# A change to a kernel

A Trainium2 kernel in raw Bass. Each change is traced through the code before it is run; then its result is given, and at the end why.

## The inputs

From the reference program:

~~~python
D_MODEL = 1024
BATCH = 1
SEQ = 1024
DEPTH = 2
N_META = 16
N_A_LAYERS = DEPTH // 2
N_B_LAYERS = DEPTH - N_A_LAYERS
POOL_WINDOWS = (2, 4, 8, 16)
N_POOL_GROUPS = len(POOL_WINDOWS)
POOL_GROUP_DIM = D_MODEL // N_POOL_GROUPS
HEAD_DIM = 64
N_Q_HEADS = D_MODEL // HEAD_DIM
N_KV_HEADS = max(1, N_Q_HEADS // 8)
GROUP = N_Q_HEADS // N_KV_HEADS
ATTN_DIM = N_Q_HEADS * HEAD_DIM
KV_DIM = N_KV_HEADS * HEAD_DIM
WINDOW = 128
BLOCK = 128
N_BUCKETS = 32
MAX_DISTANCE = 128
D_FF = (((8 * D_MODEL + 2) // 3 + 255) // 256) * 256
EPS = 1e-6
PAD_FRONT = (-N_META) % BLOCK
DEPTH_2 = 1
D_MIX = D_MODEL
D_A = D_MIX // 2
D_B = D_MIX - D_A
HEAD_A = 64
G_A = D_A // HEAD_A
HEAD_B = 64
H_B = D_B // HEAD_B
CHUNK = 128
DECAY_RANK = 64
ICLR_RANK = 64
LN_EPS = 1e-5
GN_EPS = 64e-5
ALPHA = (2 * DEPTH_2) ** 0.25
BETA = (8 * DEPTH_2) ** -0.25
N_COLS_A = 3 * D_A
N_COLS_B = 4 * D_B + DECAY_RANK + ICLR_RANK
N_COLS = N_COLS_A + N_COLS_B
_drawn_inputs = setup_inputs
def setup_inputs(seed=0):
    out = dict(first_inputs(seed))
    for name, value in second_inputs(seed + 1).items():
        if name != "x":
            out[name + "_2"] = value
    return out
def setup_inputs(seed=0):
    import zlib
    import numpy as np
    out = dict(_drawn_inputs(seed))
    spreads = {}
    factors = {'b_k': 24.984,
     'b_q': 3.522,
     'sinks': 8.0,
     'ln_v_g_2': 6.254,
     'ln_v_b_2': 28.554,
     'w_up_2': 4.854,
     'k_k_2': 25.876,
     'gn_g_2': 8.0,
     'gn_b_2': 42.921,
     'ln_b_2': 2.858,
     'b_spatial_2': 3.606}
    for name, (base, spread) in spreads.items():
        noise = np.random.default_rng([zlib.crc32(name.encode()), seed]).standard_normal(out[name].shape)
        drawn = base * np.exp(spread * noise) if base else spread * noise
        out[name] = __import__('jax').numpy.asarray(drawn.astype(out[name].dtype))
    for name, factor in factors.items():
        out[name] = (out[name] * factor).astype(out[name].dtype)
    return out
~~~

## The kernel

This version passes the check below. Parts that the changes do not touch are left out, as marked.

~~~python
import concourse.bass as bass
from concourse import mybir
from contextlib import ExitStack, contextmanager
from itertools import count, groupby
f32 = mybir.dt.float32
f32r = mybir.dt.float32r
ALU = mybir.AluOpType
ACT = mybir.ActivationFunctionType
P = 128
D = 1024
KC = D // P
SEQ = 1024
META = 16
NT = SEQ // P
TOK = META + SEQ
# ... lines 16 to 21 left out
HD = 64
PAD = P - META
# ... lines 24 to 33 left out
C_HOT = C_MPREV + 4 * META
# ... lines 35 to 39 left out
C_IND = C_CAUS + P
C_BACK = C_IND + 4 * 8
C_TRIX64 = C_BACK + 4 * P
# ... lines 43 to 51 left out
DA = 512
GA = DA // HD
COLS_A = 3 * DA
NB = 17
# ... lines 56 to 123 left out
class Builder:
    def __init__(self, nc, ctx, ins, out):
        self.nc, self.ctx, self.ins, self.out = nc, ctx, ins, out
        self.eps = self.sb(ctx, "eps", [P, 1])
        self.ident = self.sb(ctx, "identity", [P, P])
# ... lines 129 to 136 left out
        self.Y = self.sb(ctx, "Y", [P, NT + 1, D])
# ... lines 138 to 145 left out
    def sb(self, ctx, name, shape, dt=f32, side="left"):
        return ctx.enter_context(self.nc.sbuf_tensor(name, shape, dt, side=side))
    def ps(self, ctx, name, shape, dt=f32):
        return ctx.enter_context(self.nc.psum_tensor(name, shape, dt))
    def sem(self, ctx, name):
        handle = ctx.enter_context(self.nc.semaphore(name))
        self.scopes[-1].append(handle)
        return handle
    @contextmanager
    def stage(self, within=False):
        with ExitStack() as ctx:
            self.scopes.append([])
            yield ctx
            used = self.scopes.pop()
            if within:
                self.scopes[-1].extend(used)
            elif used:
                nums = sorted({handle.num for handle in used})
                runs = [list(run) for _, run in groupby(nums, key=lambda n, i=count(): n - next(i))]
                with self.nc.Block() as block:
                    @block.gpsimd
                    def _(pool):
                        for run in runs:
                            pool.sem_clear(range(run[0], run[-1] + 1))
    def alloc_x(self, ctx, name, tokens, side="left"):
# ... lines 171 to 173 left out
        self.XH = self.sb(ctx, name + "XH", [P, KC, tokens], f32r, side)
        self.XL = self.sb(ctx, name + "XL", [P, KC, tokens], f32r, side)
# ... lines 176 to 182 left out
def pool_stage(b, fetch, residual, store, post_gain, pre_gain, bias):
    nc, ins = b.nc, b.ins
# ... lines 185 to 188 left out
    with b.stage() as ctx:
        cst = b.sb(ctx, "pool_constants", [P, C_HOT])
# ... lines 191 to 196 left out
        scale = b.sb(ctx, "pool_scale_rows", [P, D])
# ... lines 198 to 206 left out
        tp = b.ps(ctx, "pool_tp", [P, KC, P])
# ... lines 208 to 214 left out
        def cols(t):
            return slice(TILES_META[t][0], TILES_META[t][0] + TILES_META[t][1])
        def placed(x, t):
            if t == 0:
                return x.rearrange("p k (i w) -> p k i w", i=2)[:, :, :, 0:META // 2]
            at = P * (t - 1) + (META // 2 if t <= 4 else META)
# ... lines 221 to 229 left out
        with nc.Block() as block:
# ... lines 231 to 263 left out
            def _(pool):
                pool.memset(b.eps[:, :], EPS).then_inc(s["eps"], 1)
                pool.wait_ge(s["eps"], 1)
                bias.gpsimd(pool)
                pool.wait_ge(s["bands"], 16)
                for t in range(N):
                    pool.wait_ge(s["rs"], t + 1)
                    if t >= 3:
                        pool.wait_ge(s["pt"], t - 1)
                    src = cst[0:rows(t), C_BAND:C_MBAND] if t else cst[0:META, C_MBAND:C_HOT]
                    pool.tensor_scalar(bs[0:rows(t), t % 3, 0:src.shape[1]], src, st[0:rows(t), 2, t:t + 1], None, ALU.mult).then_inc(s["bs"], 1)
# ... lines 275 to 312 left out
            def _(dve):
# ... lines 314 to 316 left out
                def low(t):
                    if 0 <= t < N:
                        dve.wait_ge(s["xh"], t + 1)
                        dve.tensor_tensor(placed(b.XL, t), gathered(turned(t), t), placed(b.XH, t).bitcast(f32), ALU.subtract).then_inc(s["xl"], 1)
# ... lines 321 to 422 left out
class Tail:
    STEPS = 5
    def __init__(self, b, ctx, name, tiles, residual, store, post_gain, pre_gain=None, modulate=None, cols=None,
                 ready=None, junk=None, tp=None, sole=False, loads=2, slots=2, lag_2=2, lag_h=3, lag_l=None):
# ... lines 427 to 430 left out
        self.cols = cols or (lambda t: slice(tiles[t][0], tiles[t][0] + tiles[t][1]))
# ... lines 432 to 438 left out
        self.scale = b.sb(ctx, name + "scale", [P, KC]) if modulate else None
# ... lines 440 to 442 left out
        self.tp = tp if tp is not None else b.ps(ctx, name + "tp", [P, slots, KC, P])
# ... lines 444 to 507 left out
        s, st, Y = self.s, self.st, self.b.Y
# ... lines 509 to 528 left out
    def scalar_high(self, act, t):
        s = self.s
        if 0 <= t < self.N:
# ... lines 532 to 536 left out
            for i, f in enumerate(self._halves(t)):
                act.wait_ge(s["tp"], t + i + 1)
                if self.modulate:
                    for k in range(f.start, f.stop):
# ... lines 541 to 544 left out
                        act.activation(self.xn[:, t % 2, P * k:P * (k + 1)], self.tp[:, t % self.slots, k, 0:r], ACT.Identity,
                                       bias=self.shift[:, k:k + 1], scale=self.scale[:, k:k + 1]).then_inc(s["xf"], 1)
# ... lines 547 to 564 left out
        s, st, Y = self.s, self.st, self.b.Y
# ... lines 566 to 587 left out
        s, st, Y, xn = self.s, self.st, self.b.Y, self.xn
# ... lines 589 to 636 left out
def strassen_ffn(b, fetch, name, layer, off, NS, make_tail, first_gain):
    nc, ins = b.nc, b.ins
# ... lines 639 to 650 left out
    with b.stage() as ctx:
        ps = b.ps(ctx, name + "ps", [P, 8, 512])
# ... lines 653 to 669 left out
        Y = b.Y[:, :, :].rearrange("p t d -> p (t d)")
# ... lines 671 to 673 left out
        raw, low, high = (rawE_plain[:, :, :], rawO), (lowE[:, :, :], lowO), (highE[:, :, :], highO)
# ... lines 675 to 678 left out
        def cache(j):
            x, at = (xh_flat, j) if j < in_h else (xl_flat, j - in_h)
# ... lines 681 to 694 left out
        tp = ps[:, bank_b[0]:bank_b[0] + 4].rearrange("p (s c) (f t) -> p s (c f) t", s=2, t=P)
# ... lines 696 to 802 left out
        with nc.Block() as block:
# ... lines 804 to 946 left out
            def _(pool):
                if off:
                    def gather(par, i, h_at, used):
                        pool.wait_ge(s["h"], h_at)
                        pool.wait_ge(s["meta"], used)
                        pool.tensor_copy(mt[:, par, META // 2 * i:META // 2 * (i + 1)], tm[:, par, 1 + i, 0, 0:META // 2]).then_inc(s["mt"], 1)
                    for q in range(2):
                        for i in range(2):
                            pool.wait_ge(s["h"], 2 * q + i + 1)
                            pool.tensor_copy(mt[:, q, META // 2 * i:META // 2 * (i + 1)], tm[:, 0, 1 + i, 0, 0:META // 2]).then_inc(s["mt"], 1)
                    def pair(m):
                        for par in range(2):
                            for i in range(2):
                                gather(par, i, 4 * m + 2 * par + i + 5, m + 2)
                    for m in range(N // 2):
                        pair(m)
# ... lines 963 to 1127 left out
            def _(dve):
# ... lines 1129 to 1163 left out
                    dve.tensor_tensor(sx[:, n, 1], sx_plain[:, n, 1], sx[:, n, 0].bitcast(f32), ALU.subtract).then_inc(s["sl"], 1)
# ... lines 1165 to 1182 left out
                def at(m, par):
# ... lines 1184 to 1252 left out
                    dve.tensor_tensor(quarter(b.XL, 0, 1), s2, quarter(b.XH, 0, 1).bitcast(f32), ALU.subtract).then_inc(s["sl"], 1)
# ... lines 1254 to 1351 left out
            def _(pe):
# ... lines 1353 to 1366 left out
                def meta_down(par, strip, first):
                    for x in range(2):
                        at = 32 * (strip + x)
# ... lines 1370 to 1453 left out
                def emptied(p, t):
                    if p == "P2" and off and t >= 2:
                        pe.wait_ge(s["c"], 3 * N)
                    if p == "P1":
                        pe.wait_ge(s["c"], 3 * N)
                        pe.wait_ge(s["g2"], N)
                        if off:
                            pe.wait_ge(s["mout"], 2)
                    if p in ("P5", "P3", "P7"):
                        pe.wait_ge(s["ev"], {"P5": 0, "P3": 4, "P7": 8}[p] + t + 1)
                    if p in ("P6", "P4"):
                        pe.wait_ge(s["acc"], {"P6": 0, "P4": 8}[p] + t + 1)
# ... lines 1466 to 1474 left out
                for n in range(LAST):
# ... lines 1476 to 1497 left out
                    if off and n == 7:
                        pe.wait_ge(s["strips"], 4)
                        for y in range(2):
                            if y:
                                pe.wait_ge(s["msum"], 2)
                            for x in range(2):
                                at = slice(32 * x + 64 * y, 32 * x + 64 * y + META)
# ... lines 1505 to 1529 left out
def project_features(b, fetch, name, chunks, small, evac_act, evac_dve=None, raws=3, guests=(), banks=4, within=False, ready_split=False):
    M = len(chunks)
    units = [(m, n, c0, w) for m in range(M) for n, (c0, w) in enumerate(chunks[m][1])]
# ... lines 1533 to 1535 left out
    for m, (_, _, gain) in enumerate(chunks):
# ... lines 1537 to 1561 left out
            def _(sp):
                for i in range(2, PIECES):
                    sp.dma_start(pieces[i], chunks[0][0][:, pair(i)]).then_inc(s_piece[i], 16)
                for dst, src in small:
                    sp.dma_start(dst, src).then_inc(s["small"], 16)
                for m in range(M):
                    if m >= raws:
                        sp.wait_ge(s["lo"], ready(m - raws))
                    if m:
                        sp.dma_start(raw[:, m % raws], chunks[m][0]).then_inc(s[f"r{m % raws}"], 16)
                    for guest in guests:
                        guest.sync(sp, m)
                fetch(sp)
                for guest in guests:
                    guest.sync(sp, M)
            @block.gpsimd
            def _(pool):
                for guest in guests:
                    guest.gpsimd(pool)
# ... lines 1581 to 1653 left out
            def _(pe):
                done = s["dve"] if evac_dve else s["act"]
                for m in range(M):
                    for guest in guests:
                        guest.tensor(pe, m)
                    if m:
                        pe.wait_ge(s["lo"], ready(m))
                    for us in ([of[0]] if m == 0 else [[u] for u in of[m]]):
                        for k in range(KC):
                            if m == 0 and k % 2 == 0 and k // 2 >= BEGIN:
                                pe.wait_ge(s["lo"], k // 2 - BEGIN + 1)
                            wh, wl = wH[:, m % 2, k], wL[:, m % 2, k]
                            if m == 0 and k // 2 < BEGIN:
                                wh, wl = (x[:, P * k:P * (k + 1)] for x in (b.first_high, b.first_low))
                            for u in us:
                                _, n, c0, w = units[u]
                                if u >= banks and k == 0:
                                    pe.wait_ge(done, u - banks + 1)
                                o = pr[:, u % banks, 0:w]
                                xh, xl = b.XH[:, k, c0:c0 + w], b.XL[:, k, c0:c0 + w]
                                pe.matmul(o, wh, xh, start=(k == 0), stop=False)
                                pe.matmul(o, wh, xl, start=False, stop=False)
                                last = pe.matmul(o, wl, xh, start=False, stop=(k == KC - 1))
                                if k == KC - 1:
                                    last.then_inc(s["unit"], 1)
                for guest in guests:
                    guest.tensor(pe, M)
# ... lines 1681 to 1697 left out
            def _(sp):
                for i in range(parts * NP):
                    c, k = i // NP, 2 * (i % NP)
                    if i >= raws:
                        sp.wait_ge(s["lo"], i - raws + 2 - BEGIN)
                    if i == 0:
                        sp.dma_start(lone[1], src[:, 1, 512 * order[0]:512 * (order[0] + 1)]).then_inc(s["k1"], 16)
                    else:
                        sp.dma_start(raw[:, i % raws], src[:, k:k + 2, 512 * order[c]:512 * (order[c] + 1)]).then_inc(s[f"r{i % raws}"], 16)
                    if i == 0:
                        for dst, a in small:
                            sp.dma_start(dst, a).then_inc(s["small"], 16)
                fetch(sp)
                if side:
                    side.sync(sp)
                if tail:
                    tail.load_gains(sp)
                    tail.sync(sp)
            @block.gpsimd
            def _(pool):
                if side:
                    side.gpsimd(pool)
                if tail:
                    tail.gpsimd(pool)
# ... lines 1722 to 1833 left out
class BiasTable:
    W = 3 * P
    COPIES = 16
    def __init__(self, b):
        self.b = b
        self.table = b.nc.dram_tensor("bias_table", [HEADS, P, self.W], f32, kind="Internal").ap()
# ... lines 1840 to 1847 left out
        ins = self.b.ins
# ... lines 1849 to 1868 left out
    def emptied(self, pe):
        pe.wait_ge(self.s_ge, 1)
# ... lines 1871 to 1889 left out
        Y = b.Y[:, :, :].rearrange("p t d -> p (t d)")
# ... lines 1891 to 1898 left out
        ins, s = self.b.ins, self.s
# ... lines 1900 to 1929 left out
            dve.scalar_tensor_tensor(self.acc, self.w[k % 2], self.cs[:, k:k + 1], self.acc, ALU.mult, ALU.add).then_inc(s["sum"], 1)
# ... lines 1931 to 1981 left out
def attention_stage(b, KT, V, QT, bias_rows, sinks):
# ... lines 1983 to 1985 left out
    with b.stage() as ctx:
# ... lines 1987 to 1992 left out
        tp = b.ps(ctx, "attn_tp", [P, 2, 4, P])
# ... lines 1994 to 2069 left out
            def _(pool):
                for u in range(U):
                    i = u % 4
                    pool.wait_ge(s["rd"], u + 1)
                    share = rden[:, i].rearrange("p (e o) -> p e o", o=1).broadcast_to([P, 2, 2 * P])
                    pool.tensor_tensor(pr[:, i, :, 0:2 * P], pr[:, i, :, 0:2 * P], share, ALU.mult).then_inc(s["pn"], 1)
            @block.scalar
            def _(act):
                for k in range(1, LAST):
                    if k < U + 1:
                        u = k - 1
                        i = u % 4
                        if u == 0:
                            act.wait_ge(s["less"], 2)
                        if u >= 4:
                            act.wait_ge(s["tp"], u - 3)
                            act.wait_ge(s["rd"], u - 3)
                        for e in range(2):
                            act.wait_ge(s["max"], 2 * u + e + 1)
                            act.activation(pr[:, i, e], lg[:, u % NP, e], ACT.Exp, bias=nm[:, i, e:e + 1], scale=-1.0, accum_out=den[:, i, e:e + 1]).then_inc(s["exp"], 1)
                    if 3 <= k < U + 3:
                        u = k - 3
                        act.wait_ge(s["tp"], u + 1)
                        if u >= 2:
                            act.wait_ge(s["pv"], u - 1)
                        act.activation(pT[:, u % 2], tp[:, u % 2], ACT.Copy).then_inc(s["pT"], 1)
                    if 4 <= k < U + 4:
                        u = k - 4
                        n, p, _ = unit(u)
                        act.wait_ge(s["pv"], u + 1)
                        act.activation(b.XH[:, p, P * n:P * (n + 1)], op[:, u % 2, 0:P], ACT.Copy).then_inc(s["xh"], 1)
def fetch_gate(b, sp, layer):
    b.fetch_first(sp, b.ins["w_gate_up"][layer][0][:, 0:4])
def layer1_mixer(b, residual_out, x1, ada_rows, bias_table):
    ins = b.ins
    with b.stage() as ctx:
# ... lines 2106 to 2110 left out
        with b.stage() as c2:
# ... lines 2112 to 2115 left out
            bv = b.sb(c2, "bv", [P, 1])
# ... lines 2117 to 2124 left out
            bias = BiasGuest(b, c2, bias_table.table, bias_rows, sinks)
            bias.end = len(chunks)
            ada = AdaGuest(b, c2, ada_rows, len(chunks) - 1)
            def evac(act, m, n, c0, w, bank, _, u):
                cols = slice(P + c0, P + c0 + w) if c0 < SEQ else slice(PAD, P)
# ... lines 2130 to 2157 left out
        self.sq = b.sb(ctx, "sq", [P, NT, DA])
        self.gv = b.sb(ctx, "gv", [P, DA])
        self.bv = b.sb(ctx, "bv_ln", [P, DA])
        self.ws = b.sb(ctx, "ws", [P, GA, P])
        self.bs = b.sb(ctx, "bs", [P, GA])
        self.eps = b.sb(ctx, "ln_eps", [P, 1])
# ... lines 2164 to 2167 left out
        ins, s_in = self.b.ins, self.s["in"]
# ... lines 2169 to 2176 left out
        pool.tensor_tensor(self.sq[:, :, :], self.V, self.V, ALU.mult).then_inc(s["sq"], 1)
# ... lines 2178 to 2233 left out
class GateGuest(Guest):
# ... lines 2235 to 2237 left out
        self.b, self.PB, self.out_a, self.bonus_out, self.gate_out = b, PB, out_a, bonus_out, gate_out
        self.a = b.Y[:, 0:4]
        self.lw = b.Y[:, 4:8].rearrange("p a (t f) -> p (a t) f", f=DA)
        self.low = PB[:, 16]
        self.up, self.w0 = PB[:, 15, 0:DA], PB[:, 15, DA:2 * DA]
        self.part = PB[:, 8]
        self.sq = (PB[:, 9], PB[:, 10])
        self.sd = PB[:, 11, 0:256]
        self.rn = (PB[:, 11, 256:512], PB[:, 11, 512:768])
        self.staged = (PB[:, 16], b.Y[:, NT])
        self.cols = b.sb(ctx, "gate_cols", [P, 5, 4])
        self.blk = b.sb(ctx, "blk", [P, P])
        self.ind = b.sb(ctx, "kk_ind", [P, 32])
        self.back = b.sb(ctx, "kk_back", [P, P])
        self.eps = b.sb(ctx, "kk_eps", [P, 1])
# ... lines 2253 to 2273 left out
        ins, s = self.b.ins, self.s
# ... lines 2275 to 2298 left out
    def gpsimd(self, pool):
        pool.memset(self.eps[:, :], 1e-12).then_inc(self.s["eps"], 1)
    def scalar_step(self, act, m):
        s, gp, cols = self.s, self.gp, self.cols
        if m == 1:
            act.wait_ge(self.units["dve"], 2)
            act.activation(self.low[0:HD], self.low[0:HD], ACT.Tanh).then_inc(s["th"], 1)
        if 2 <= m < 6:
# ... lines 2307 to 2310 left out
            for h in range(2):
                act.activation(self.a[:, c, 512 * h:512 * (h + 1)], gp[:, 2 * h + 1], ACT.Sigmoid, bias=cols[:, 0, c:c + 1]).then_inc(s["rate"], 1)
# ... lines 2313 to 2315 left out
        if 4 <= m < 8:
            c = m - 4
            act.wait_ge(s["eps"], 1)
            act.wait_ge(s["ind"], c + 1)
            if c:
                act.wait_ge(s["rn"], c)
            act.activation(self.sd, gp[:, 4, 0:256], ACT.Sqrt, bias=self.eps[:, :]).then_inc(s["sd"], 1)
        if 3 <= m < 7:
# ... lines 2324 to 2327 left out
            act.wait_ge(self.units["dve"], 2 * (1 + c) + 2)
            act.activation(self.PB[:, 12 + c], self.PB[:, 4 + c], ACT.Copy, scale=cols[:, 1, c:c + 1]).then_inc(s["raw"], 1)
            if c >= 2:
                act.wait_ge(s["ind"], c - 1)
            act.wait_ge(s["raw"], c + 1)
            act.activation(self.sq[c % 2], self.PB[:, 12 + c], ACT.Square).then_inc(s["sq"], 1)
        if 14 <= m < 17:
            c = m - 14
            act.wait_ge(self.units["dve"], 2 * (13 + c) + 2)
            act.activation(self.staged[c % 2], self.staged[c % 2], ACT.Silu).then_inc(s["silu"], 1)
        if m == NB:
            for h in range(2):
                act.wait_ge(self.units["dve"], 2 * (NB - 1) + h + 1)
                last = self.staged[1][:, 512 * h:512 * (h + 1)]
                act.activation(last, last, ACT.Silu).then_inc(s["silu"], 1)
    def vector(self, dve, m):
        s, gp, cols, PB = self.s, self.gp, self.cols, self.PB
        if m == 2:
            dve.wait_ge(s["in"], 176)
            dve.tensor_scalar(cols[:, 4], cols[:, 2], -1.0, 1.0, ALU.mult, ALU.add).then_inc(s["cols"], 1)
# ... lines 2348 to 2352 left out
        if 5 <= m < 9:
            c = m - 5
            dve.wait_ge(s["sd"], c + 1)
            if c >= 2:
                dve.wait_ge(s["back"], c - 1)
            dve.reciprocal(self.rn[c % 2], self.sd).then_inc(s["rn"], 1)
        if 3 <= m < 7:
            c = m - 3
            dve.wait_ge(s["cols"], 1)
# ... lines 2362 to 2364 left out
            dve.wait_ge(self.units["dve"], 2 * (1 + c) + 2)
            dve.scalar_tensor_tensor(self.part, self.a[:, c], cols[:, 2, c:c + 1], PB[:, 4 + c], ALU.mult, ALU.mult).then_inc(s["part"], 1)
            dve.wait_ge(s["raw"], c + 1)
            dve.wait_ge(s["part"], c + 1)
            dve.scalar_tensor_tensor(PB[:, 4 + c], PB[:, 4 + c], cols[:, 4, c:c + 1], self.part, ALU.mult, ALU.add).then_inc(s["key"], 1)
        if 6 <= m < 10:
            c = m - 6
            dve.wait_ge(s["back"], c + 1)
            dve.wait_ge(s["sq"], c + 1)
# ... lines 2374 to 2377 left out
        if 10 <= m < 14:
            c = m - 10
            dve.wait_ge(s["sum"], c + 1)
            dve.wait_ge(self.units["dve"], 2 * (9 + c) + 2)
            for h in range(2):
                x = slice(512 * h, 512 * (h + 1))
                dve.tensor_tensor(self.staged[c % 2][:, x], gp[:, 2 * (c % 2) + h], PB[:, 8 + c, x], ALU.mult).then_inc(s["bv"], 1)
        if 9 <= m < 13:
# ... lines 2386 to 2390 left out
            dve.wait_ge(self.units["dve"], 2 * (5 + c) + 2)
            dve.wait_ge(s["key"], c + 1)
            dve.scalar_tensor_tensor(self.staged[c % 2], PB[:, c], cols[:, 3, c:c + 1], PB[:, 4 + c], ALU.mult, ALU.mult).then_inc(s["rk"], 1)
    def tensor(self, pe, m):
# ... lines 2395 to 2407 left out
        if 4 <= m < 8:
            c = m - 4
            pe.wait_ge(s["sq"], c + 1)
            if c:
                pe.wait_ge(s["sd"], c)
            for j in range(4):
                mm = pe.matmul(gp[32 * j:32 * (j + 1), 4, 0:256], self.ind[:, :], self.sq[c % 2][:, 256 * j:256 * (j + 1)], start=True, stop=True)
            mm.then_inc(s["ind"], 1)
        if 6 <= m < 10:
# ... lines 2417 to 2426 left out
            mm.then_inc(s["back"], 1)
        if 10 <= m < 14:
# ... lines 2429 to 2431 left out
            if c >= 2:
                pe.wait_ge(s["bv"], 2 * (c - 1))
            for h in range(2):
                mm = pe.matmul(gp[:, 2 * (c % 2) + h], self.blk[:, :], self.staged[c % 2][:, 512 * h:512 * (h + 1)], start=True, stop=True)
            mm.then_inc(s["sum"], 1)
def recurrent_inputs(b, PB, tris, out_a, bonus_out, gate_out):
    ins = b.ins
    with b.stage() as ctx:
# ... lines 2440 to 2443 left out
        s_zero, s_diff = b.sem(ctx, "shift_zero"), b.sem(ctx, "shift_diff")
        gates = GateGuest(b, ctx, PB, tris, out_a, bonus_out, gate_out)
        order = gates.ORDER
        started = []
        def evac_act(act, m, n, c0, w, bank, s_dve, u):
            if not started:
                started.append(1)
                act.activation(shifted[:, :, 0:1], mu[:, 0:2].rearrange("p (a o) -> p a o", o=1), ACT.Copy, scale=0.0).then_inc(s_zero, 1)
# ... lines 2452 to 2454 left out
        def evac_dve(dve, m, n, c0, w, bank, s_dve, u):
# ... lines 2456 to 2460 left out
            dve.tensor_tensor(diff[u % 2][:, 0:w], before, now, ALU.subtract).then_inc(s_diff, 1)
# ... lines 2462 to 2466 left out
class Marks:
    def __init__(self, sem, names):
        self.sem, self.names, self.n = sem, names, 0
    def mark(self, ins, name):
        assert self.names[self.n % len(self.names)] == name, (self.names[self.n % len(self.names)], name)
        self.n += 1
        ins.then_inc(self.sem, 1)
    def wait(self, eng, t, name):
        if t >= 0:
            eng.wait_ge(self.sem, t * len(self.names) + self.names.index(name) + 1)
def recurrence_stage(b, PB, kk, ab, lw, tris, later):
    nc, ins = b.nc, b.ins
    H = CHUNK
    LV = 6
    HL = 2 * (LV - 1)
    r, k, v = (PB[:, 4 * i:4 * i + 4] for i in range(3))
    with b.stage() as ctx:
        cst = b.sb(ctx, "masks", [P, 3 + LV, 2, H])
# ... lines 2485 to 2499 left out
        S = b.sb(ctx, "S", [P, 4, H])
# ... lines 2501 to 2506 left out
        s_in, s_c, s_cen, s_later = (b.sem(ctx, "rec_" + n) for n in ("in", "const", "center", "later"))
        def marks(name, names):
            return Marks(b.sem(ctx, "rec_" + name), names)
        halves = range(HL)
        pa = marks("pe_pre", ["cum", "ab", "ab1", "ak", "tx", "tab", "tkv"])
        pp = marks("pe_p", [f"p{h}" for h in halves])
# ... lines 2513 to 2528 left out
        def at(e, q):
# ... lines 2530 to 2552 left out
        with nc.Block() as block:
            @block.sync
            def _(sp):
                src = ins["cst"][:, C_TRIX64:C_END].rearrange("p (l t) -> p l t", t=H)
                for i in range(2):
                    sp.dma_start(cst[:, :, i], src).then_inc(s_in, 16)
                for dst, kept in later:
                    sp.dma_start(dst, kept).then_inc(s_later, 16)
                b.fetch_first(sp, ins["w_out_2"][0:P, 0:512])
                sp.wait_ge(s_later, 16 * len(later))
            @block.gpsimd
            def _(pool):
                pool.memset(S[:, :, :], 0.0).then_inc(s_c, 1)
                pool.wait_ge(s_in, 32)
                pool.tensor_scalar(center[:, :], cst[:, 1, 0], -1.0 / HD, None, ALU.add).then_inc(s_cen, 1)
                def other(t, l):
                    da.wait(pool, t, "lt1")
                    if l >= 3:
                        pp.wait(pool, t, f"p{2 * (l - 3) + 1}")
                    else:
                        pp.wait(pool, t - 1, f"p{2 * (l + LV - 4) + 1}")
                    po.mark(pool.tensor_tensor(Uo[:, slot(t, l)], LT[:, t % 2], wide(lvl[l]), ALU.mult), f"u{l}")
                def start(t):
                    da.wait(pool, t, "xm")
                    pi.mark(pool.tensor_tensor(turned(t), turned(t), wide(eye), ALU.add), "eye")
                    other(t, 1)
                start(0)
                for t in range(NT):
                    for l in range(2, LV):
                        other(t, l)
                    if t + 1 < NT:
                        start(t + 1)
            @block.scalar
            def _(act):
# ... lines 2587 to 2607 left out
                def middle(t, h):
                    g = h % 2
                    pp.wait(act, t, f"p{h}")
# ... lines 2611 to 2754 left out
            def _(pe):
# ... lines 2756 to 2800 left out
                def turn(t, pair, n):
                    aa.wait(pe, t, "xi" if n == "tab" else "tab")
                    da.wait(pe, t, "kt")
                    for c in range(4):
                        for i, src in enumerate(pair):
                            for q in range(2):
                                for e in range(2):
                                    mm = pe.matmul(wk[at(e, q), e, 4 * H * i + H * c:4 * H * i + H * (c + 1)], src[rows(e), c, chunk(t, q)], center[rows(e), :] if src is v else b.ident[rows(e), rows(e)], start=True, stop=True)
                    pa.mark(mm, n)
# ... lines 2810 to 2847 left out
                def closed(t):
# ... lines 2849 to 2855 left out
                    for c in range(4):
                        for q in range(2):
                            for e in range(2):
                                mm = pe.matmul(wk[rows(e), q, H * c:H * (c + 1)], T[at(e, q), t % 3, 0, head(e, c)], XT(t, e, c, q), start=True, stop=True)
# ... lines 2860 to 2862 left out
                    for c in range(4):
                        for q in range(2):
                            for e in range(2):
                                mm = pe.matmul(ch[at(e, q), head(e, c)], XT(t, e, c, q), MV[at(e, q), head(e, c)], start=True, stop=True)
                    pw.mark(mm, "uu")
                def chain(t, n):
# ... lines 2869 to 2880 left out
                    elif n in ("sa0", "sa1"):
# ... lines 2882 to 2886 left out
                        for c in range(4):
                            for e in range(2):
                                mm = pe.matmul(ch[at(e, q), head(e, c)], WT[rows(e), q, c], S[rows(e), c], start=True, stop=True)
                    elif n in ("st0", "st1"):
                        dd.wait(pe, t, f"sa{q}1")
                        for c in range(4):
                            for i, right in ((2, T[:, t % 3, 3]), (1, SA)):
                                for e in range(2):
                                    mm = pe.matmul(ch[rows(e), H * c:H * (c + 1)], T[at(e, q), t % 3, i, head(e, c)], right[at(e, q), head(e, c)], start=(i == 2), stop=(i == 1))
                    else:
                        da.wait(pe, t, "rk")
                        dd.wait(pe, t, "sx1" if q else "sa01")
                        for c in range(4):
                            for i, left in ((0, SA), (1, T[:, t % 3, 3])):
                                for e in range(2):
                                    mm = pe.matmul(yp[rows(e), P * c + H * q:P * c + H * (q + 1)], left[at(e, q), head(e, c)], RBK[at(e, q), t % 3, i, head(e, c)],
# ... lines 2903 to 2911 left out
                turn(0, (kk, ab), "tab")
                pe.wait_ge(s_cen, 1)
                turn(0, (k, v), "tkv")
                steps = {1: ("ys0",), 3: ("sa0",), 4: ("st0",), 5: ("sa1", "ys1"), 6: ("y0",), 7: ("st1",), 8: ("y1",)}
                for t in range(NT + 1):
                    more = t + 1 < NT
                    for h in halves:
# ... lines 2919 to 2925 left out
                        if more:
# ... lines 2927 to 2933 left out
                                inverse_start(t + 1)
                            if h == 8:
                                turn(t + 1, (kk, ab), "tab")
                            if h == 9:
                                turn(t + 1, (k, v), "tkv")
                        if h == 5 and t < NT:
                            values(t)
                        if t < NT:
                            product(t, h)
                        if h:
                            if t < NT:
                                update(t, h - 1)
                        elif t:
                            update(t - 1, HL - 1)
# ... lines 2948 to 2975 stand in the diff
                sp.dma_start(*joined).then_inc(s["joined"], 16)
                sp.wait_ge(s["joined"], 16)
            @block.gpsimd
            def _(pool):
                pool.memset(eps[:, :], 64e-5).then_inc(s["eps"], 1)
                for i in range(8):
                    c, t = sl(i)
                    pool.wait_ge(s["aff"], i + 1)
# ... lines 2984 to 3066 stand in the diff
    XS = 3
    def __init__(self, b, ctx, x, out, ready):
        self.b, self.x, self.out, self.ready = b, x, out, ready
        self.rx = b.sb(ctx, "fin_x", [P, self.XS, 512])
        self.z = b.sb(ctx, "fin_z", [P, 2, D])
        self.g = b.sb(ctx, "fin_g", [P, D])
        self.be = b.sb(ctx, "fin_b", [P, D])
        self.eps = b.sb(ctx, "fin_eps", [P, 1])
        self.st = b.sb(ctx, "fin_st", [P, NT, 2, 6])
        self.mv = b.sb(ctx, "fin_mv", [P, NT, 2])
        self.sd = b.sb(ctx, "fin_sd", [P, 3, NT])
        self.s = {n: b.sem(ctx, "fin_" + n) for n in ("x0", "x1", "x2", "gb", "eps", "z", "st", "mv", "sd", "rs", "shift", "c", "n", "o", "out")}
        self.pieces = [(t, slice(0, D)) for t in range(NT - 1)] + [(NT - 1, slice(512 * h, 512 * (h + 1))) for h in range(2)]
    def load_gains(self, sp):
        sp.dma_start(self.g[:, :], rows_of(self.b.ins["ln_g_2"])).then_inc(self.s["gb"], 16)
        sp.dma_start(self.be[:, :], rows_of(self.b.ins["ln_b_2"])).then_inc(self.s["gb"], 16)
    def sync(self, sp):
        s, N = self.s, len(self.pieces)
        for u in range(2 * NT + 5):
# ... lines 3086 to 3091 left out
            if i >= 0:
                t, cols = self.pieces[i]
                sp.wait_ge(s["o"], i + 1)
                sp.dma_start(self.out[0, P * t:P * (t + 1), cols], self.b.Y[:, t, cols]).then_inc(s["out"], 16)
        sp.wait_ge(s["out"], 16 * N)
    def gpsimd(self, pool):
        pool.memset(self.eps[:, :], 1e-5).then_inc(self.s["eps"], 1)
    def scalar(self, act, k):
        s = self.s
        if k == 0:
            act.wait_ge(s["eps"], 1)
        if k < NT:
            act.wait_ge(s["mv"], k + 1)
            act.activation(self.sd[:, 0, k:k + 1], self.mv[:, k, 1:2], ACT.Sqrt, bias=self.eps[:, :]).then_inc(s["sd"], 1)
# ... lines 3106 to 3108 left out
            for t, cols in self.pieces:
                if t == k:
                    act.activation(self.z[:, t % 2, cols], self.b.Y[:, t, cols], ACT.Identity, bias=self.sd[:, 2, t:t + 1], scale=self.sd[:, 1, t:t + 1]).then_inc(s["c"], 1)
# ... lines 3112 to 3118 left out
    def vector(self, dve, k):
        s, z, sd = self.s, self.z, self.sd
# ... lines 3121 to 3125 left out
        for i, (t, cols) in enumerate(self.pieces):
            if t == k - 1:
                dve.wait_ge(s["c"], i + 1)
                dve.tensor_tensor(z[:, t % 2, cols], z[:, t % 2, cols], self.g[:, cols], ALU.mult).then_inc(s["n"], 1)
                dve.wait_ge(s["n"], i + 1)
                dve.tensor_tensor(self.b.Y[:, t, cols], z[:, t % 2, cols], self.be[:, cols], ALU.add).then_inc(s["o"], 1)
        if k < NT:
            dve.wait_ge(s["sd"], k + 1)
            dve.reciprocal(sd[:, 1, k:k + 1], sd[:, 0, k:k + 1]).then_inc(s["rs"], 1)
            dve.wait_ge(s["rs"], k + 1)
            dve.scalar_tensor_tensor(sd[:, 2, k:k + 1], self.mv[:, k, 0:1], -1.0, sd[:, 1, k:k + 1], ALU.mult, ALU.mult).then_inc(s["shift"], 1)
    def tensor(self, pe, t):
        pass
def second_block(b, x4, ada_rows, right, early):
    nc, ins = b.nc, b.ins
    gate = ada_rows[0, 2 * D:3 * D]
    out_a = nc.dram_tensor("out_a", [P, NT, DA], f32, kind="Internal").ap()
    gmlp_stage(b)
    early.close()
    left = ExitStack()
    PB = b.sb(left, "PB", [P, NB, SEQ])
    bonus_out = nc.dram_tensor("bonus", [P, 4, SEQ], f32, kind="Internal").ap()
    gate_out = nc.dram_tensor("gates", [P, 3, SEQ], f32, kind="Internal").ap()
    tris = b.sb(left, "tris", [P, 2, CHUNK])
    recurrent_inputs(b, PB, tris, out_a, bonus_out, gate_out)
    right.close()
    with ExitStack() as ctx:
        bv = b.sb(ctx, "bonus_in", [P, 4, SEQ])
# ... lines 3154 to 3165 stand in the diff
                       lambda dve, c, t, bank: dve.tensor_tensor(b.Y[:, t, 512 * c:512 * (c + 1)], bank, gate_rows[:, 512 * c:512 * (c + 1)], ALU.mult),
                       make_tail=lambda ctx, ready: FinalTail(b, ctx, x4, b.out, ready))
def program(nc, ins, out):
    with ExitStack() as ctx:
        b = Builder(nc, ctx, ins, out)
        b.s_first = b.sem(ctx.enter_context(b.stage()), "first_weights")
        meta, x = ins["meta_tokens"], ins["x"]
        with ExitStack() as first, ExitStack() as early:
            b.alloc_x(first, "b1", TOK, "right")
            b.first_high = b.sb(early, "first_high", [P, 512], f32r)
            bias_table = BiasTable(b)
            pool_stage(b, lambda sp: fetch_gate(b, sp, 0), lambda t: meta if t == 0 else x[0, P * (t - 1):P * t, :], b.res[0], ins["norm_mix_post"][0], ins["norm_ffn_pre"][0], bias_table)
            def fetch_keys(sp):
                b.fetch_first(sp, ins["w_k"].rearrange("(k p) f -> p k f", p=P)[:, 0:4])
                sp.dma_start(b.gains_kv[:, :], ins["gains_kv"]).then_inc(b.s_first, 16)
                b.fetched += 1
            def gain_keys(dve):
                w = b.first[:, :].rearrange("p (k f) -> p k f", f=P)
                g = b.gains_kv[:, 0:4].rearrange("p (k o) -> p k o", o=1).broadcast_to([P, 4, P])
                return dve.tensor_tensor(w, w, g, ALU.mult)
            strassen_ffn(b, fetch_keys, "f0", 0, META, 2, lambda ctx, ready, tp: Tail(
                b, ctx, "p1", TILES_META, lambda t: b.res[0][TILES_META[t][0]:TILES_META[t][0] + TILES_META[t][1], :], b.res[1], ins["norm_ffn_post"][0], sole=True, loads=3,
                cols=lambda t: slice(P * (t - 1), P * t) if t else slice(SEQ, TOK), ready=ready, tp=tp), gain_keys)
            ada_rows = nc.dram_tensor("ada_rows", [1, 3 * D], f32, kind="Internal").ap()
# ... lines 3190 to 3192 left out
            strassen_ffn(b, lambda sp: b.fetch_first(sp, ins["w_in_2"][0:P, 512:1024]), "f1", 1, 0, 1, lambda ctx, ready, tp: Tail(
                b, ctx, "p3", TILES_SEQ, lambda t: x3[P * t:P * (t + 1), :], x4, ins["norm_ffn_post"][1], modulate=(scale1, shift), sole=True, loads=4, ready=ready, tp=tp, junk=b.Y[:, NT]), None)
            second_block(b, x4, ada_rows, first, early)
def kernel(**inputs):
# ... lines 3197 to 3200 left out
    ins = {n[3:]: nc.dram_tensor(n, a.shape, mybir.dt.from_np(a.dtype), kind="ExternalInput").ap() for n, a in arrays.items()}
    out = nc.dram_tensor("out", (1, SEQ, D), f32, kind="ExternalOutput").ap()
# ... lines 3203 to 3205 left out
~~~

## The check

Each version is built for the chip and then run in the instruction-level simulator with its race detector on. The run must end, and the outputs must be finite and agree with the reference within bounds. A version can fail by a data race, a semaphore race, a deadlock, NaN or inf, wrong values, a read of memory that it has not written, or a refusal by the build. The simulator fills memory that was never written with NaN and refuses most reads of bytes that still belong to an earlier tile.

## Change 1, to the kernel above

~~~diff
--- before.py
+++ after.py
@@ -2948,28 +2948,25 @@
 def recurrent_output(b, PB, bv, later, joined, gates):
     nc, ins = b.nc, b.ins
     y, gated = PB[:, 0:4], PB[:, 12:16]
+    sq = PB[:, 4:8].rearrange("p c (i t) -> p (c i) t", t=512)
+    a = joined[0]
+    TH = NT // 2
     with b.stage() as ctx:
         ind = b.sb(ctx, "gn_ind", [P, 4, 8])
-        back = b.sb(ctx, "gn_back", [8, 4, P])
         eps = b.sb(ctx, "gn_eps", [P, 1])
         cols = b.sb(ctx, "gn_cols", [P, 2, 4])
-        sq = b.sb(ctx, "gn_sq", [P, 8, 512])
-        sd = b.sb(ctx, "gn_sd", [8, 2, 2, 512])
+        sd = b.sb(ctx, "gn_sd", [P, 2, TH * 8])
+        rs = b.sb(ctx, "gn_rs", [P, 2, TH * 8])
+        pv = b.ps(ctx, "gn_var", [P, 512])
         pp = b.ps(ctx, "gn_ps", [P, 4, 512])
-        s = {n: b.sem(ctx, "gn_" + n) for n in ("in", "eps", "mm", "dve", "act", "sq", "rs", "aff", "sum", "out", "gates", "joined")}
-        units = [("var", i) for i in range(2)] + [("back", i) for i in range(8)]
-        def emptied(eng, u):
-            if units[u][0] == "var":
-                eng.wait_ge(s["act"], units[u][1] + 1)
-            else:
-                eng.wait_ge(s["dve"], units[u][1] + 1)
+        tp = b.ps(ctx, "join_tp", [P, 2, 4, P])
+        s = {n: b.sem(ctx, "gn_" + n) for n in ("in", "eps", "var", "sq", "sd", "rs", "back", "norm", "aff", "sum", "out", "gh", "gl", "gates", "joined", "tp", "h", "l")}
         def sl(i):
             return i % 4, slice(512 * (i // 4), 512 * (i // 4 + 1))
         with nc.Block() as block:
             @block.sync
             def _(sp):
                 sp.dma_start(ind[:, :, :], ins["cst"][:, C_IND:C_BACK].rearrange("p (f h) -> p f h", h=8)).then_inc(s["in"], 16)
-                sp.dma_start(back[:, :, :], ins["cst"][0:8, C_BACK:C_TRIX64].rearrange("h (f p) -> h f p", p=P)).then_inc(s["in"], 16)
                 sp.dma_start(cols[:, 0], ins["gn_g_2"]).then_inc(s["in"], 16)
                 sp.dma_start(cols[:, 1], ins["gn_b_2"]).then_inc(s["in"], 16)
                 sp.dma_start(*later).then_inc(s["gates"], 16)
@@ -2984,83 +2981,117 @@
                     pool.tensor_tensor(y[:, c, t], y[:, c, t], bv[:, c, t], ALU.add).then_inc(s["sum"], 1)
             @block.tensor
             def _(pe):
-                pe.wait_ge(s["in"], 64)
-                for u, (what, i) in enumerate(units):
-                    if u >= 4:
-                        emptied(pe, u - 4)
-                    if what == "var":
+                def variance(h):
+                    for t in range(TH):
                         for c in range(4):
-                            pe.wait_ge(s["sq"], 4 * i + c + 1)
-                            mm = pe.matmul(pp[0:8, u % 4], ind[:, c], sq[:, 4 * i + c], start=(c == 0), stop=(c == 3))
-                    else:
-                        pe.wait_ge(s["rs"], i // 4 + 1)
-                        mm = pe.matmul(pp[:, u % 4], back[:, i % 4], sd[:, i // 4, 1], start=True, stop=True)
-                    mm.then_inc(s["mm"], 1)
+                            if t == 0:
+                                pe.wait_ge(s["sq"], 4 * h + c + 1)
+                            at = 8 * (TH * h + t)
+                            mm = pe.matmul(pv[:, at:at + 8], sq[:, 4 * h + c, P * t:P * (t + 1)], ind[:, c], start=(c == 0), stop=(c == 3))
+                    mm.then_inc(s["var"], 1)
+                def back(h):
+                    pe.wait_ge(s["rs"], h + 1)
+                    for c in range(4):
+                        if h:
+                            pe.wait_ge(s["norm"], c + 1)
+                        for t in range(TH):
+                            for e in range(2):
+                                at = 8 * t + 2 * c + e
+                                mm = pe.matmul(pp[HD * e:HD * (e + 1), c, P * t:P * (t + 1)], rs[:, h, at:at + 1].broadcast_to([P, HD]), b.ident[:, :], start=True, stop=True)
+                        mm.then_inc(s["back"], 1)
+                def turn(t):
+                    if t == 0:
+                        pe.wait_ge(s["joined"], 16)
+                    if t >= 2:
+                        pe.wait_ge(s["l"], t - 1)
+                    for c in range(4):
+                        mm = pe.transpose(tp[:, t % 2, c], a[:, t, P * c:P * (c + 1)], b.ident[:, :])
+                    mm.then_inc(s["tp"], 1)
+                pe.wait_ge(s["in"], 48)
+                variance(0)
+                variance(1)
+                back(0)
+                for t in range(3):
+                    turn(t)
+                back(1)
+                for t in range(3, NT):
+                    turn(t)
             @block.scalar
             def _(act):
+                def affine(i):
+                    c, t = sl(i)
+                    act.wait_ge(s["norm"], i + 1)
+                    act.activation(y[:, c, t], y[:, c, t], ACT.Identity, bias=cols[:, 1, c:c + 1], scale=cols[:, 0, c:c + 1]).then_inc(s["aff"], 1)
+                def high(i):
+                    c, t = sl(i)
+                    act.wait_ge(s["out"], i + 1)
+                    act.activation(b.XH[:, 4 + c, t], gated[:, c, t], ACT.Copy).then_inc(s["gh"], 1)
+                def join(t):
+                    act.wait_ge(s["tp"], t + 1)
+                    act.activation(b.XH[:, 0:4, P * t:P * (t + 1)], tp[:, t % 2], ACT.Copy).then_inc(s["h"], 1)
                 act.wait_ge(s["eps"], 1)
                 for i in range(8):
                     c, t = sl(i)
                     act.activation(sq[:, i], y[:, c, t], ACT.Square).then_inc(s["sq"], 1)
-                for i in range(2):
-                    act.wait_ge(s["mm"], i + 1)
-                    act.activation(sd[:, i, 0], pp[0:8, i], ACT.Sqrt, bias=eps[0:8, :], scale=1.0 / HD).then_inc(s["act"], 1)
-                act.wait_ge(s["in"], 64)
-                for i in range(8):
-                    c, t = sl(i)
-                    act.wait_ge(s["dve"], i + 1)
-                    act.activation(y[:, c, t], y[:, c, t], ACT.Identity, bias=cols[:, 1, c:c + 1], scale=cols[:, 0, c:c + 1]).then_inc(s["aff"], 1)
+                for h in range(2):
+                    act.wait_ge(s["var"], h + 1)
+                    act.activation(sd[:, h], pv[:, 8 * TH * h:8 * TH * (h + 1)], ACT.Sqrt, bias=eps[:, :], scale=1.0 / HD).then_inc(s["sd"], 1)
+                act.wait_ge(s["in"], 48)
+                for i in range(4):
+                    affine(i)
+                for t in range(2):
+                    join(t)
+                for i in range(4, 8):
+                    affine(i)
+                    high(i - 4)
+                    join(i - 2)
+                for i in range(4, 8):
+                    if i < 6:
+                        join(i + 2)
+                    high(i)
             @block.vector
             def _(dve):
-                for i in range(8 + 4):
-                    if i < 8:
-                        c, t = sl(i)
-                        u = 2 + i
-                        if i % 4 == 0:
-                            h = i // 4
-                            dve.wait_ge(s["act"], h + 1)
-                            dve.reciprocal(sd[:, h, 1], sd[:, h, 0]).then_inc(s["rs"], 1)
-                        dve.wait_ge(s["mm"], u + 1)
-                        dve.wait_ge(s["sq"], i + 1)
-                        dve.tensor_tensor(y[:, c, t], y[:, c, t], pp[:, u % 4], ALU.mult).then_inc(s["dve"], 1)
-                    if i >= 4:
-                        c, t = sl(i - 4)
-                        dve.wait_ge(s["sum"], i - 3)
-                        dve.wait_ge(s["gates"], 16)
-                        dve.tensor_tensor(gated[:, c, t], gates[c][:, t], y[:, c, t], ALU.mult).then_inc(s["out"], 1)
-def join_stage(b, PB, a):
-    nc = b.nc
-    gate = PB[:, 12:16]
-    with b.stage() as ctx:
-        tp = b.ps(ctx, "join_tp", [P, 2, 4, P])
-        s_tp, s_h, s_l, s_gh, s_gl = (b.sem(ctx, "join_" + n) for n in ("tp", "h", "l", "gh", "gl"))
-        with nc.Block() as block:
-            @block.tensor
-            def _(pe):
-                for t in range(NT):
-                    if t >= 2:
-                        pe.wait_ge(s_l, t - 1)
-                    for c in range(4):
-                        mm = pe.transpose(tp[:, t % 2, c], a[:, t, P * c:P * (c + 1)], b.ident[:, :])
-                    mm.then_inc(s_tp, 1)
-            @block.scalar
-            def _(act):
-                for t in range(NT):
-                    if t % 2 == 0:
-                        c = t // 2
-                        act.activation(b.XH[:, 4 + c], gate[:, c], ACT.Copy).then_inc(s_gh, 1)
-                    act.wait_ge(s_tp, t + 1)
-                    act.activation(b.XH[:, 0:4, P * t:P * (t + 1)], tp[:, t % 2], ACT.Copy).then_inc(s_h, 1)
-            @block.vector
-            def _(dve):
-                for t in range(NT):
-                    if t % 2 == 0:
-                        c = t // 2
-                        dve.wait_ge(s_gh, c + 1)
-                        dve.tensor_tensor(b.XL[:, 4 + c], gate[:, c], b.XH[:, 4 + c].bitcast(f32), ALU.subtract).then_inc(s_gl, 1)
-                    dve.wait_ge(s_h, t + 1)
+                def inverse(h):
+                    dve.wait_ge(s["sd"], h + 1)
+                    dve.reciprocal(rs[:, h], sd[:, h]).then_inc(s["rs"], 1)
+                def norm(i):
+                    c, t = sl(i)
+                    dve.wait_ge(s["back"], i + 1)
+                    dve.wait_ge(s["sq"], i + 1)
+                    dve.tensor_tensor(y[:, c, t], y[:, c, t], pp[:, c], ALU.mult).then_inc(s["norm"], 1)
+                def gate(i):
+                    c, t = sl(i)
+                    dve.wait_ge(s["sum"], i + 1)
+                    dve.wait_ge(s["gates"], 16)
+                    dve.tensor_tensor(gated[:, c, t], gates[c][:, t], y[:, c, t], ALU.mult).then_inc(s["out"], 1)
+                def low(i):
+                    c, t = sl(i)
+                    dve.wait_ge(s["gh"], i + 1)
+                    dve.tensor_tensor(b.XL[:, 4 + c, t], gated[:, c, t], b.XH[:, 4 + c, t].bitcast(f32), ALU.subtract).then_inc(s["gl"], 1)
+                def join(t):
+                    dve.wait_ge(s["h"], t + 1)
                     o = (slice(None), slice(0, 4), slice(P * t, P * (t + 1)))
-                    dve.tensor_tensor(b.XL[o], tp[:, t % 2], b.XH[o].bitcast(f32), ALU.subtract).then_inc(s_l, 1)
+                    dve.tensor_tensor(b.XL[o], tp[:, t % 2], b.XH[o].bitcast(f32), ALU.subtract).then_inc(s["l"], 1)
+                inverse(0)
+                inverse(1)
+                for i in range(4):
+                    norm(i)
+                for t in range(2):
+                    join(t)
+                for i in range(4, 8):
+                    norm(i)
+                    gate(i - 4)
+                    join(i - 2)
+                    if i > 4:
+                        low(i - 5)
+                low(3)
+                for i in range(4, 8):
+                    if i < 6:
+                        join(i + 2)
+                    gate(i)
+                    if i > 4:
+                        low(i - 1)
+                low(7)
 class FinalTail:
     STEPS = 1
     ALPHA = 2 ** 0.25
@@ -3154,12 +3185,12 @@
         kk, ab = PB[:, 12:16], b.Y[:, 0:4]
         lw = b.Y[:, 4:8].rearrange("p a (t f) -> p (a t) f", f=DA)
         recurrence_stage(b, PB, kk, ab, lw, tris, [(bv[:, :, :], bonus_out)])
-        gates = b.sb(ctx, "gates_in", [P, 3, SEQ])
+        gates = PB[:, 8:11]
         a = b.Y[:, 0:4].rearrange("p a (t f) -> p (a t) f", f=DA)
-        recurrent_output(b, PB, bv, (gates[:, :, :], gate_out), (a, out_a), [gates[:, c] for c in range(3)] + [b.Y[:, NT]])
-    with ExitStack() as right:
+        right = ExitStack()
         b.alloc_x(right, "b3", SEQ, "right")
-        join_stage(b, PB, a)
+        recurrent_output(b, PB, bv, (gates, gate_out), (a, out_a), [gates[:, c] for c in range(3)] + [b.Y[:, NT]])
+    with right:
         left.close()
         gate_rows = b.Y[:, NT]
         project_tokens(b, lambda sp: None, "w_out_", ins["w_out_2"], 2, [(gate_rows, rows_of(gate))],
~~~

### Trace

1. The diff, hunk by hunk.
- Hunk 1: `sq` becomes a view of `PB[:, 4:8]`; `a = joined[0]`; `TH = 4`; `back` is dropped; `sd`, `rs` are [128, 2, 32]; PSUM holds `pv` [128, 512], `pp` [128, 4, 512], `tp` [128, 2, 4, 128]; new semaphores var, sd, back, norm, gh, gl, tp, h, l; three DMAs on "in".
- Hunk 2: TensorE gets `variance`, `back`, `turn`; ScalarE gets `affine`, `high`, `join`; VectorE gets `inverse`, `norm`, `gate`, `low`, `join`; `join_stage` is removed.
- Hunk 3: `gates = PB[:, 8:11]`; `alloc_x` of "b3" moves before `recurrent_output`.

2. Space. PSUM: `pv` 512 × 4 B = 2 KiB, one bank; `pp` four banks; `tp` 2 × 4 × 128 × 4 B = 4 KiB, two banks. The total is 7 of 8. SBUF: XH and XL (2 × 8 × 1024 × 4 B = 64 KiB) now live during this stage, while `gn_sq` (16 KiB), `gates_in` (12 KiB), the old `gn_sd` (8 KiB) and `gn_back` (2 KiB) go. Visible: Y 36, PB 68, `bv` 16, X 64, about 185 KiB. The other Builder allocations are left out, so the total cannot be formed.

3. Aliases. `r, k, v` are `PB[:, 0:4]`, `[4:8]`, `[8:12]`. `sq` overwrites k and `gates` overwrites v, both read in `recurrence_stage`, an earlier Block. `y` is `[0:4]`, `gated` is `[12:16]`, and `gates[3]` is `b.Y[:, NT]`, apart from `a` in `b.Y[:, 0:4]`. `sq[:, i]` is written by Square i before its readers wait on "sq". In the view, index i is row 4 + i//2, half i%2; writer and reader use the same index 4h + c, so the layouts match.

4. Semaphore "in": `ind`, `cols[:, 0]`, `cols[:, 1]` give 3 × 16 = 48, and both engines wait for 48, the full count.

5. `variance(h)`. Output columns are `at = 8 * (TH * h + t)`: h = 0 writes 0..31, h = 1 writes 32..63. All are among `pv`'s 512 columns, one 2 KiB bank, and lhsT `sq[..., P*t:P*(t+1)]` gives M = 128, so all four quadrants are written. Each group of four (c = 0..3) closes before the next `start=True`; the Trainium skill, "PSUM — Partial Sum Buffer", states that a first matmul clears bits, not data, so the finished groups keep their sums.

6. Who reads `pv` while TensorE writes it? TensorE runs `variance(0)` then `variance(1)`. The only waits in `variance(1)` are `pe.wait_ge(s["sq"], 4 * h + c + 1)`, values 5..8, at t = 0. ScalarE issues all eight Squares first, then for h = 0 `act.wait_ge(s["var"], 1)` and the Sqrt reading `pv[:, 0:32]`. "var" reaches 1 when the last matmul of `variance(0)` completes. From then on TensorE may issue the 16 matmuls of `variance(1)` into columns 32..63, each gated only by "sq".

7. Is the Sqrt for h = 0 ordered against those writes? It does not wait for var ≥ 2, and `variance(1)` does not wait for sd ≥ 1. The likely timing: Squares 0..3 release `variance(0)`; the matmul c = 3, t = 0 of `variance(1)` waits for sq = 8, the last Square. Thirteen matmuls follow that point, and the Sqrt is the instruction directly behind the last Square on ScalarE, with var ≥ 1 probably long met. So the read of columns 0..31 and the writes of columns 32..63 start together. The Trainium skill, "PSUM — Partial Sum Buffer", states that a TensorE write and a ScalarE read in the same bank and quadrant collide even at disjoint columns, and that guarding must go by bank. In the earlier version the two halves used `pp[0:8, 0]` and `pp[0:8, 1]`, separate banks. This is a PSUM bank conflict with no edge in either direction.

8. Square against `norm`. `norm(i)` overwrites `y[:, c, t]` after `dve.wait_ge(s["sq"], i + 1)`, which closes the write-after-read.

9. `back(h)`. It waits for rs ≥ h + 1. lhsT is `rs[:, h, at:at+1]` broadcast to [128, 64] from SBUF, rhs is `b.ident`; output partitions 0..63 or 64..127, columns 128t of bank c. Column `8t + 2c + e` is head 2c + e of token tile t, giving out[feature, token] = rs[token, head]. Whether the builder accepts a zero-step stationary operand, the Trainium skill does not say. For h = 1, bank c is rewritten after `norm ≥ c + 1`. "back" counts 1..4 then 5..8, and `norm(i)` waits for i + 1 and reads bank i % 4 while TensorE writes another bank.

10. `turn(t)`. Slot t % 2 is one bank. `turn(2)` waits for l ≥ 1; VectorE `join(0)` waited for h ≥ 1, so ScalarE's read is done too. VectorE's read of a slot follows ScalarE's through "h"; ScalarE's `join(t+2)` follows tp ≥ t + 3, which follows l ≥ t + 1. `turn(0)` waits for joined = 16 before reading `a`.

11. Deadlock, run by hand. TensorE: back(0), turn 0, 1, 2, back(1), turn 3..7. VectorE norm 0..3 need back 1..4, met. ScalarE affine 0..3, join 0, 1 need tp 1, 2, met. VectorE join 0, 1 give l = 2; turn(2) runs; back(1) needs norm 1..4, met; turn(3) needs l ≥ 2.
- i = 4: norm(4); gate(0) needs sum 1 from affine(0); ScalarE affine(4), high(0), join(2) with tp 3; VectorE join(2) gives l = 3; turn(4) runs.
- i = 5: norm(5), gate(1), join(3) needs h 4: affine(5), high(1), join(3) with tp 4, met; low(0) needs gh 1.
- i = 7: join(5) needs tp 6, which needs l ≥ 4, met at i = 5; low(3) needs gh 4 from high(3), after gate(3).
- Tail: ScalarE join(6) needs tp 7 (l ≥ 5), high(4) needs gate(4), which follows VectorE join(6) (h 7), met; join(7), high(5..7), low(4..7) follow in the same pattern.
No cycle appears.

12. Removed `join_stage` waits: gh, tp, h, l all reappear. The Block boundary that ordered `gated` and `a` is replaced by `high(i)` waiting on out ≥ i + 1 and by the "joined" wait. XH rows 0..3 and 4..7 are written by separate functions and cover all 1024 columns. `gate(i)` reads `y` after sum ≥ i + 1 and `gates` after 16.

13. Weighing. One fault shows in the printed lines: the Sqrt on `pv[:, 0:32]` is unordered against `variance(1)` writing the same bank, early in the stage, and the timing makes overlap likely. A refusal for SBUF space or the broadcast lhsT would come earlier, but the first rests on unseen lines, and on the second the Trainium skill does not say. If the detector tracked only exact addresses the version could pass. The forecast is a PSUM bank conflict on `pv`.

Verdict before the run: it fails with a data race (chance of passing: 17 in 100).

### Result

The version failed with a data race.

~~~text
PsumBankConflict: PSUM bank conflict (core 0): Activation READ(gn_var) and the earlier PE WRITE(gn_var) both use PSUM bank 0, partitions 0-31, and nothing orders them: the earlier instruction is PE instruction #15162 and engine Activation is only synchronized with PE instructions through #15153.
Prior Instruction I-22491 :  PE Matmult out=[dt.float32@gn_var_set+48:[[512, 128], [1, 8]]] in=[dt.float32@gn_ind_set:[[32, 128], [1, 8]], dt.float32@PB_set+6400:[[17408, 128], [1, 128]]] start_tensor_calc=True stop_tensor_calc=False tile_size=(128, 128) tile_position=(0, 0) 
Current Instruction I-22620 : ACT Activation wait:S[gn_var]>=1 out=[dt.float32@gn_sd_set:[[64, 128], [1, 32]]] in=[dt.float32@gn_var_set:[[512, 128], [1, 32]], dt.float32@gn_eps_set:[[1, 128], [1, 1]], 0.015625, 0] func=ActivationFunctionType.Sqrt  update:S[gn_sd]++1
~~~

## Trying a fix

Steps 6 and 7 found it. The PE write at `gn_var_set+48`, #15162, is `variance(1)` with t = 2, c = 0; the Activation read is Sqrt 0, ordered only through #15153, the last matmul of `variance(0)`. `variance(1)` has to wait for "sd" at 1.

~~~diff
--- before.py
+++ after.py
@@ -2983,4 +2983,6 @@
             def _(pe):
                 def variance(h):
+                    if h:
+                        pe.wait_ge(s["sd"], h)
                     for t in range(TH):
                         for c in range(4):
~~~

Sqrt 0 follows "var" at 1 and now precedes every write of `variance(1)`; Sqrt 1 still waits for "var" at 2. No cycle arises, since ScalarE issues all eight Squares and Sqrt 0 without needing `variance(1)`. The banks of `pp` and `tp` are guarded by "back", "norm", "tp", "h" and "l". The remaining risk is a fault that this early stop hid, in later stages or in left-out lines. Chance of passing: 87 in 100.

The patched version passed the check.

The run confirms that the wait for "sd" closes the reported conflict, that no deadlock follows, and that the check finds no later fault; the patched version was not run on a chip. This is a cure: the read and the writes of one bank are now ordered. It gives up the overlap of Sqrt 0 with `variance(1)`. Another place to mend is `pv`: one bank of PSUM is free, so each half could have its own.

## Why change 1 failed

The rule comes from the Trainium skill, "PSUM — Partial Sum Buffer": two engines on one bank × quadrant at the same time collide even at disjoint columns, so the guard goes by bank. Before the change, `pp[0:8, u % 4]` gave each half its own bank, so the wait for a half's own matmuls was enough. On a chip, an overlap raises status 1004 and colliding reads mostly return wrong data, by that page; not run.

The trace in hindsight. The forecast of the trace was right. Step 7 decided it, on the column ranges of step 5 and the waits of step 6; these hold.

Step 13's doubt, "If the detector tracked only exact addresses", is settled: the write at columns 48..55 and the read of 0..31 are disjoint, and the conflict is reported by bank. Step 2 could not form the SBUF total, since lines are left out; step 3 took it that one Block ends before the next begins; step 9 left the broadcast lhsT open. The patched version keeps all three unchanged, so the build and simulator accept them; on the chip, not run. The trace named no second fault, and the run of the patched version showed none.

To carry over. When a change packs results that had separate PSUM banks into columns of one tensor, compute the bank of each slice and check that every ScalarE or VectorE read is ordered against all matmuls that write that bank and quadrant, not only those that wrote its columns: each must be finished before the read, or wait for it.
